# A change to a kernel

A Trainium2 kernel in raw Bass. Each change is traced through the code before it is run; then its result is given, and at the end why.

## The inputs

From the reference program:

~~~python
D_MODEL = 1024
BATCH = 1
SEQ = 256
DEPTH = 2
DEC_BATCH = 8
DEC_SEQ = 8
PAST_LEN = 1024
PAGE_SIZE = 128
N_A_LAYERS = DEPTH // 2
N_B_LAYERS = DEPTH - N_A_LAYERS
POOL_WINDOWS = (2, 4, 8, 16)
N_POOL_GROUPS = len(POOL_WINDOWS)
POOL_GROUP_DIM = D_MODEL // N_POOL_GROUPS
POOL_STATE = max(POOL_WINDOWS) - 1
N_HEADS = 16
HEAD_DIM = D_MODEL // N_HEADS
N_KV_HEADS = 4
HEADS_PER_KV = N_HEADS // N_KV_HEADS
CMP_BLOCK = 32
CMP_STRIDE = 16
CMP_HIDDEN = 2 * HEAD_DIM
SEL_BLOCK = 64
N_SEL = 16
WINDOW = 512
Q_BLOCK = 128
SEL_Q_BLOCK = 64
N_PAGED_SLOTS = 4
ROPE_THETA = 10000.0
SCALE = HEAD_DIM ** -0.5
N_GROUPS = 4
EXPERTS_PER_GROUP = 4
N_EXPERTS = N_GROUPS * EXPERTS_PER_GROUP
D_EXPERT = 512
TOP_K_INNER = 2
EPS = 1e-6
NEG = -1e30
TINY = 1e-30
BIG = 1e4
kernel_name = 'yoco_pool_nsa_hmoe_step'
~~~

The reference program's inputs, by name, type and shape:

~~~text
x_prompt: float32 [1, 256, 1024]
x_sample: float32 [8, 8, 1024]
state_pool: float32 [1, 8, 15, 1024]
cache_kv: float32 [80, 128, 4, 4, 64]
page_table: int32 [8, 8]
state_win: float32 [8, 512, 2, 4, 64]
norm_mix: float32 [2, 1024]
norm_ffn: float32 [2, 1024]
pool_w: float32 [1, 4, 256, 256]
pool_scale: float32 [1, 1024]
kv_norm: float32 [1024]
w_kv: float32 [1024, 1536]
k_norm: float32 [3, 64]
cmp_pe: float32 [2, 32, 64]
cmp_w1: float32 [2, 2048, 128]
cmp_b1: float32 [2, 128]
cmp_w2: float32 [2, 128, 64]
w_qg: float32 [1, 1024, 1072]
q_norm: float32 [1, 64]
w_o: float32 [1, 1024, 1024]
router_group: float32 [2, 1024, 4]
router_expert: float32 [2, 1024, 16]
w_gate_up: float32 [2, 16, 1024, 1024]
w_down: float32 [2, 16, 512, 1024]
~~~

## The kernel

This version passes the check below. Parts that the changes do not touch are left out, as marked.

~~~python
import math
from contextlib import ExitStack, contextmanager
import concourse.bass as bass
from concourse import mybir
F32 = mybir.dt.float32
F32R = mybir.dt.float32r
I32 = mybir.dt.int32
ALU = mybir.AluOpType
ACT = mybir.ActivationFunctionType
AX = mybir.AxisListType
P = 128
D = 1024
KD = D // P
SEQ, NSEQ, STEPS = 256, 8, 8
NEWTOK = NSEQ * STEPS
TOK = SEQ + NEWTOK
TILE_ROWS = (P, P, NEWTOK)
NT = len(TILE_ROWS)
PAST, PAGE = 1024, 128
NPAGE = PAST // PAGE
WIN = 512
# ... lines 22 to 25 left out
HD, NH, NKV = 64, 16, 4
HPG = NH // NKV
CHUNK = 16
HID = 2 * HD
NCP = SEQ // CHUNK - 1
NCS = PAST // CHUNK - 1
SELB = 64
NSB = PAST // SELB + 1
NE, NG, EPG, FE = 16, 4, 4, 512
CAP = 64
# ... lines 36 to 50 left out
class Map:
    WKV, WQG = 0, 12288
    HEADS = 20864
    KVROWS = HEADS + NT * 24 * HD
    WINROWS = KVROWS + NT * 4 * NKV * HD
# ... lines 56 to 64 left out
    KTN = KTP + 2 * 2 * SEQ
    VP = KTN + 2 * 2 * NEWTOK
    GS = VP + 2 * 2 * NKV * 3 * HD
    CKP = GS + 3 * NSEQ
# ... lines 69 to 76 left out
    PE = 45152
    VNEW = 18700
    SMALL = VNEW + NKV * HD
    GATEL = SMALL + 256
    RAW = (34384, 40528, 25360, 40528, 25360)
    SEL = (19216, 34384)
# ... lines 83 to 90 stand in the diff
    GIVEN = 44640
    WO = tuple(40528 + k * D for k in range(4)) + tuple(34384 + k * D for k in range(4))
    PTC = HEADS
    PTP = PTC + 2 * NKV * P + NKV * HD
    PP = 25088
class Steps:
    def __init__(self, eng, sem, base=0):
        self.eng, self.sem, self.n, self.base = eng, sem, 0, base
    def add(self, ins):
        ins.then_inc(self.sem, 1)
        self.n += 1
        self.eng.wait_ge(self.sem, self.base + self.n)
def build(nc, I, O):
    with ExitStack() as ctx:
        def sb(name, shape, dtype=F32):
            return ctx.enter_context(nc.sbuf_tensor(name, shape, dtype))
        M = {}
# ... lines 108 to 112 left out
        M["pages"] = sb("page_ids", [1, NSEQ * NPAGE], I32)
# ... lines 114 to 116 left out
        M["ps"] = [ctx.enter_context(nc.psum_tensor(f"bank{i}", [P, 512], F32)) for i in range(8)]
# ... lines 118 to 149 left out
def new_sem(nc, M, name):
    M["sems"].append(nc.alloc_semaphore(name))
# ... lines 152 to 156 left out
def const(M, name, rows=P):
    table, at, w = CONST[name]
    return M[table][0:rows, at:at + w]
def row_sums(act, scratch, stat, src, summed, rooted, scaled):
    for i, rows in enumerate(TILE_ROWS):
        act.activation(scratch[0:rows, :], src[0:rows, i, :], ACT.Square,
                       accum_out=stat[0:rows, i:i + 1]).then_inc(summed, 1)
        act.wait_ge(summed, i + 1)
    act.wait_ge(scaled, 1)
# ... lines 166 to 169 left out
    A, at = M["A"], 6 * D
# ... lines 171 to 174 left out
class Ahead:
    FREE = 10
    def __init__(self, nc, M):
        words = M["ring"][:, :, :, :].rearrange("p r a n -> p (r a n)")
        at = lambda unit, n: words[:, unit * 2 * D:unit * 2 * D + n]
        self.W1 = at(self.FREE + 4, 4096).rearrange("p (k h i n) -> p k h i n", k=2, h=2, i=8)
        self.RAW = [at(u, 4096).rearrange("p (g k n) -> p g k n", g=NPAGE, k=2) for u in (self.FREE + 2, self.FREE)]
        self.last = at(self.FREE, 512).rearrange("p (k n) -> p k n", k=2)
# ... lines 183 to 186 left out
        self.hidden, self.copied = new_sem(nc, M, "ahead_hidden_ready"), new_sem(nc, M, "ahead_hidden_copied")
# ... lines 188 to 195 left out
    def hide(self, nc, pe, M, lo, hi):
        for q in range(lo, hi):
            s, kind, half, part = q // 8, q // 4 % 2, q // 2 % 2, q % 2
            if q % 4 == 0:
                if kind == 0:
                    pe.wait_ge(self.raw_in[s], 16 * (NPAGE if s else NPAGE // 2))
                    if s == 0:
                        pe.wait_ge(self.odd_in, 16 * (NPAGE // 2))
                if s == 0:
                    pe.wait_ge(self.w_in[kind], 16)
                else:
                    pe.wait_ge(self.copied, 2 * (s - 1) + kind + 1)
            n = NKV * NPAGE * (PAGE // CHUNK)
            at = M["ps"][6 + kind][:, 1 - half:1 - half + n].rearrange("p (g n c) -> p g n c", g=NKV, n=NPAGE)
            for i in range(4 * part, 4 * part + 4):
                rhs = self.RAW[s % 2][:, :, kind, i * 32:(i + 1) * 32].rearrange("p n (g c) -> p g n c", g=NKV)
                last = pe.matmul(at, self.W1[:, kind, half, i, :], rhs, start=(half + i == 0), stop=(half + i == 8),
                                 skip_group_check=True)
            if q % 4 == 3:
                last.then_inc(self.hidden, 1)
    def copy(self, nc, act, M, m, stage):
        act.wait_ge(self.hidden, m + 1)
        nc.scalar.copy(stage, M["ps"][6 + m % 2][:, 1:257]).then_inc(self.copied, 1)
    def store(self, sp, M, s, stage):
        sp.wait_ge(self.copied, 2 * s + 2)
        sp.dma_start(M["hidden_first"][s], stage).then_inc(self.stored, 16)
def pool_mixer(nc, I, O, M):
    A, H, XT, ps, ahead = M["A"], M["H"], M["XT"], M["ps"], M["ahead"]
    gain, pscale, SP, PM, PW = pool_operands(M)
    XN = A[:, 2 * D:5 * D].rearrange("p (i n) -> p i n", i=NT)
    at = 6 * D + NPOOL * NPM + NPOOL * 2 * GD
# ... lines 227 to 229 left out
    with ExitStack() as ctx:
        sem = lambda n: new_sem(nc, M, n)
# ... lines 232 to 235 left out
        cleared, summed, scaled, rooted = sem("stats_cleared"), sem("pool_summed"), sem("pool_scaled"), sem("pool_rooted")
# ... lines 237 to 241 left out
        def _(sp):
# ... lines 243 to 251 left out
            sp.dma_start(gain, I["norm_mix"][0:1, :].broadcast_to([P, D])).then_inc(gain_in, 16)
# ... lines 253 to 255 left out
            sp.dma_start(pscale, I["pool_scale"][0:1, :].broadcast_to([P, D])).then_inc(scale_in, 16)
# ... lines 257 to 272 left out
        def _(act):
# ... lines 274 to 276 left out
            for n, i in enumerate((0, 2)):
                rows = TILE_ROWS[i]
                act.wait_ge(x_in[i], 16)
                act.activation(scratch[0:rows, :], H[0:rows, i, :], ACT.Square, accum_out=stat[0:rows, i:i + 1]).then_inc(summed, 1)
                act.wait_ge(summed, n + 1)
            act.wait_ge(scaled, 1)
# ... lines 283 to 287 left out
        def _(dve):
# ... lines 289 to 295 left out
            dve.wait_ge(summed, 2)
            V.tensor_scalar(stat[:, 4:4 + NT], stat[:, 0:NT], 1.0 / D, EPS, ALU.mult, ALU.add).then_inc(scaled, 1)
# ... lines 298 to 304 left out
            for i, rows in enumerate(TILE_ROWS):
                for half in range(2):
                    dve.wait_ge(projected, 2 * i + half + 1)
                    cols = slice(half * 512, half * 512 + 512)
                    st.add(V.tensor_tensor(prod[0:rows, cols], ps[2 + (2 * i + half) % 4][0:rows, :],
                                           pscale[0:rows, cols], ALU.mult))
                    V.tensor_tensor(H[0:rows, i, cols], H[0:rows, i, cols], prod[0:rows, cols], ALU.add).then_inc(added, 1)
# ... lines 312 to 341 left out
def row_rstd(nc, dve, st, stat, summed, scaled, rooted, width):
    dve.wait_ge(summed, NT)
    nc.vector.tensor_scalar(stat[:, 4:4 + NT], stat[:, 0:NT], 1.0 / width, EPS, ALU.mult, ALU.add)\
        .then_inc(scaled, 1)
# ... lines 346 to 348 left out
NF = FE // P
# ... lines 350 to 355 left out
BATCH = 8
# ... lines 357 to 369 left out
        e, at, src = 2 * pair + j // 4, 2 * P * (j % 4), I["w_gate_up"]
    else:
        e, at, src = 2 * pair + j % 2, 2 * P * ((j - KD) // 2), I["w_down"]
# ... lines 373 to 389 left out
def ffn_front(nc, I, M, R, layer):
    H, XT, ps, stat, XP = M["H"], M["XT"], M["ps"], M["stat"], R["xp"]
# ... lines 392 to 394 left out
    ident, first, ahead = const(M, "ident"), const(M, "first"), M["ahead"]
    T = router_tables(R)
    with ExitStack() as ctx:
        sem = lambda n: new_sem(nc, M, f"front{layer}_" + n)
        summed, scaled, rooted, chain = sem("summed"), sem("scaled"), sem("rooted"), sem("chain")
        high, low, turned, by_dve, by_act = (sem("high_ready"), sem("low_ready"), sem("turned"), sem("copied_by_dve"),
                                             sem("copied_by_act"))
        columns, lt_ready = sem("logit_columns_ready"), sem("logit_columns_copied")
# ... lines 403 to 422 left out
        def _(act):
            def square_rows(n, i):
                rows = TILE_ROWS[i]
                act.activation(scratch[0:rows], H[0:rows, i, :], ACT.Square, accum_out=stat[0:rows, i:i + 1]).then_inc(summed, 1)
                act.wait_ge(summed, n + 1)
# ... lines 428 to 430 left out
            def copy_turned(i):
                rows = TILE_ROWS[i]
                act.wait_ge(turned, 2 * i + 2)
# ... lines 434 to 445 left out
            act.wait_ge(scaled, 1)
# ... lines 447 to 458 left out
        def _(pe):
            def turn(i):
                rows = TILE_ROWS[i]
                for half in range(2):
# ... lines 463 to 466 left out
                    last.then_inc(turned, 1)
# ... lines 468 to 503 left out
        def _(dve):
# ... lines 505 to 507 left out
            def copy_turned(i):
                rows = TILE_ROWS[i]
                dve.wait_ge(turned, 2 * i + 1)
# ... lines 511 to 514 left out
            dve.wait_ge(summed, 2)
            V.tensor_scalar(stat[:, 4:4 + NT], stat[:, 0:NT], 1.0 / D, EPS, ALU.mult, ALU.add).then_inc(scaled, 1)
# ... lines 517 to 523 left out
            cols = ps[1][:, 0:32 * NT].rearrange("p (i n) -> p i n", i=NT)[:, :, 0:NG + NE]
            wide = lambda i, j, r: stat[r, 12 + i:12 + j].unsqueeze(2).broadcast_to([r.stop, j - i, NG + NE])
            V.tensor_tensor(T["L"][:, 0:2], cols[:, 0:2], wide(0, 2, slice(0, P)), ALU.mult).then_inc(groups, 1)
# ... lines 527 to 578 left out
    at, T = [0], {}
# ... lines 580 to 596 left out
def router_weights(nc, dve, M, R, exp_in, exp_out, ready, listed, chain):
    V, T = nc.vector, router_tables(R)
    st = Steps(dve, chain)
# ... lines 600 to 602 left out
    V.tensor_tensor(T["gsub"], lg, T["gbest"].broadcast_to([P, NT, NG]), ALU.subtract).then_inc(exp_in, 1)
# ... lines 604 to 640 left out
def moe(nc, I, O, M, R, layer):
    H, ps, XP, RW = M["H"], M["ps"], R["xp"], M["ring"]
    ident, slots = const(M, "ident"), const(M, "slots")
# ... lines 644 to 646 left out
    with ExitStack() as ctx:
# ... lines 648 to 656 left out
        sem = lambda n: new_sem(nc, M, f"moe{layer}_{n}")
# ... lines 658 to 675 left out
        DG = part(end + (KD + 2 * NF) * TOK, NT, P)
# ... lines 677 to 683 left out
        def over_list(eng, n, body, before=None, behind=None):
# ... lines 685 to 743 left out
        def _(pe):
# ... lines 745 to 788 left out
            def turn_scatter(p):
                cols = slice((2 * p % BATCH) * CAP, (2 * p % BATCH + 2) * CAP)
# ... lines 791 to 840 left out
            if layer == 0:
                early_hidden.hide(nc, pe, M, 16, 24)
                pe.wait_ge(early_hidden.copied, 6)
# ... lines 844 to 1010 left out
def view(M, at, *dims):
    n = 1
    for d in dims:
        n *= d
    names = "abcd"[:len(dims)]
    if at < Map.UPPER:
        assert at + n <= Map.UPPER
        v = M["arena"][:, KD * TOK + at:KD * TOK + at + n]
    else:
        v = M["A"][:, at - Map.UPPER:at - Map.UPPER + n]
    if len(dims) == 1:
        return v
    return v.rearrange(f"p ({' '.join(names)}) -> p {' '.join(names)}", **dict(zip(names, dims)))
# ... lines 1024 to 1034 left out
def project(nc, I, O, M):
    XT, XT2, ps, stat = M["XT"], view(M, Map.XT2, KD, TOK), M["ps"], M["stat"]
# ... lines 1037 to 1050 left out
    orders = [range(NC)] * (NT - 1) + [(1, 2, 3, 4, 0, 5)]
    def place(i, m):
        n = i * NC + m
        return (ps[n % 8], slice(0, P)) if i < NT - 1 else (ps[4 + m // 2], slice(m % 2 * NEWTOK, m % 2 * NEWTOK + NEWTOK))
    heads_from = [NC] * (NT - 1) + [4]
    KV4, WN2 = view(M, Map.KVROWS, NT, 4, NKV * HD), view(M, Map.WINROWS, NT, 2, NKV * HD)
# ... lines 1057 to 1063 stand in the diff
        rows = TILE_ROWS[i]
        src, at = ((HEADS, 8), (QR, 0))[which]
        a = at + 2 * HPG * j + 2 * h
        return src[0:rows, i, a:a + 2, :].rearrange("p g d -> p (g d)")
    def key_pair(br, i, j):
        rows = TILE_ROWS[i]
        src = KV4[0:rows, i, 2] if br == 0 else WN2[0:rows, i, 0]
        return src[:, j * P:(j + 1) * P]
    batches = []
    for i in range(2):
        for which in range(2):
            for j in range(2):
                batches.append(([query_pair(which, i, j, h) for h in range(HPG)], P,
                                QT[which][:, j, :, i * P:(i + 1) * P]))
        batches.append(([key_pair(br, i, j) for br in range(2) for j in range(2)], P, KTP[:, :, i * P:(i + 1) * P]))
    for which in range(2):
        for j in range(2):
            batches.append(([query_pair(which, 2, j, h) for h in range(HPG)], NEWTOK, QS[which][:, j]))
    batches.append(([key_pair(br, 2, j) for br in range(2) for j in range(2)], NEWTOK, KTN))
    NB = len(batches)
    LATE = 10
    with ExitStack() as ctx:
        sem = lambda n: new_sem(nc, M, "proj_" + n)
        weights_in, gains_in = M["weights_in"], sem("gains_landed")
        product, copied, parts = sem("product_ready"), sem("product_copied"), sem("part_copied")
        squared, scaled, rooted = sem("squares_ready"), sem("mean_ready"), sem("root_ready")
        gained = sem("gains_entered")
        chain, roped, kv_stored, stored = sem("chain"), sem("rows_roped"), sem("prompt_rows_stored"), M["rows_stored"]
        turned, by_dve, by_act = sem("batch_turned"), sem("batch_copied_by_dve"), sem("batch_copied_by_act")
        zeroed, gl, gsum = sem("zeroed"), sem("gate_rows_spread"), sem("gates_summed")
        summed, mean, root, scale_in = sem("row_squares_summed"), sem("row_means"), sem("row_roots"), sem("row_scales_ready")
# ... lines 1095 to 1098 left out
        def _(sp):
# ... lines 1100 to 1103 left out
            for lo, hi, src in ((0, 4, I["k_norm"][1:2, :]), (4, 8, I["k_norm"][2:3, :]), (8, 24, I["q_norm"][0:1, :])):
                sp.dma_start(GAIN[:, lo:hi, :], src.unsqueeze(1).broadcast_to([1, hi - lo, HD])
                             .broadcast_to([P, hi - lo, HD])).then_inc(gains_in, 16)
# ... lines 1107 to 1110 left out
            sp.dma_start(O["new_win_sample"][:, 0:WIN - STEPS], I["state_win"][:, STEPS:WIN]).then_inc(stored, 16)
# ... lines 1112 to 1114 left out
            for i in range(NT):
                if i == 2:
# ... lines 1117 to 1119 left out
                    sp.wait_ge(turned, 1)
# ... lines 1121 to 1132 left out
        def _(pe):
# ... lines 1134 to 1147 left out
            for i in range(NT - 1):
                for c in orders[i]:
# ... lines 1150 to 1160 left out
                    if n >= 8:
                        pe.wait_ge(copied, n - 7)
# ... lines 1163 to 1167 left out
            pe.wait_ge(copied, 8)
# ... lines 1169 to 1176 left out
            for n, (srcs, w, dst) in enumerate(batches):
                if n == 0:
                    pe.wait_ge(copied, 2 * NC)
# ... lines 1180 to 1188 left out
                last.then_inc(turned, 1)
            pe.wait_ge(gl, 3)
            pe.wait_ge(copied, NT * NC)
# ... lines 1192 to 1200 left out
        def _(act):
            def square_heads(i, rows, flat):
                act.wait_ge(copied, i * NC + heads_from[i])
                act.wait_ge(parts, 2 * (i + 1))
                if i:
                    act.wait_ge(scaled, i)
                act.activation(SQ[0:rows].rearrange("p h d -> p (h d)"), flat, ACT.Square).then_inc(squared, 1)
                act.wait_ge(scaled, i + 1)
                act.activation(stat[0:rows, 16:40], stat[0:rows, 40:64], ACT.Sqrt).then_inc(rooted, 1)
            for i, rows in enumerate(TILE_ROWS):
                act.activation(scratch[0:rows, :], H[0:rows, i, :], ACT.Square, accum_out=stat[0:rows, i:i + 1]).then_inc(summed, 1)
                act.wait_ge(summed, i + 1)
# ... lines 1213 to 1215 left out
            for i, rows in enumerate(TILE_ROWS):
# ... lines 1217 to 1223 left out
                for m, c in enumerate(orders[i]):
# ... lines 1225 to 1228 left out
                    for last, (dst, at) in zip((len(dests[c]) == 1, True), dests[c]):
# ... lines 1230 to 1233 left out
                        act.activation(dst, src, ACT.Copy, scale=stat[r, 12 + i:13 + i]).then_inc(copied if last else parts, 1)
                if heads_from[i] == NC:
                    square_heads(i, rows, flat)
            act.wait_ge(copied, NT * NC)
            act.activation(gates[:, :, :], gates[:, :, :], ACT.Sigmoid).then_inc(parts, 1)
            for n in list(range(LATE)) + list(range(LATE + 1, len(batches), 2)):
                act.wait_ge(turned, n + 1)
                copy_batch(n, True).then_inc(by_act, 1)
        @block.vector
        def _(dve):
            V = nc.vector
            st = Steps(dve, chain)
            def copy_rows(m, T, gi, done):
# ... lines 1247 to 1249 left out
                V.tensor_tensor(T[:, 4 * half:4 * half + 4, i * P:i * P + rows],
                                ps[4 + m % 4][:, 0:4 * rows].rearrange("p (k t) -> p k t", k=4),
                                gT[:, gi, 4 * half:4 * half + 4].unsqueeze(2).broadcast_to([P, 4, rows]), ALU.mult).then_inc(done, 1)
# ... lines 1253 to 1263 left out
            for i, rows in enumerate(TILE_ROWS):
# ... lines 1265 to 1267 left out
                V.tensor_scalar(stat[r, 40:64], stat[r, 16:40], 1.0 / HD, EPS, ALU.mult, ALU.add).then_inc(scaled, 1)
# ... lines 1269 to 1271 left out
                st.add(V.tensor_tensor(x, x, stat[r, 40:64].unsqueeze(2).broadcast_to([rows, 24, HD]), ALU.mult))
# ... lines 1273 to 1275 left out
                c = cos[r, i].unsqueeze(1).broadcast_to([rows, 24, HD // 2])
                s = sin[r, i].unsqueeze(1).broadcast_to([rows, 24, HD // 2])
                dst = [(0, 4, KV[r, i, 2 * KW:3 * KW].rearrange("p (g d) -> p g d", g=NKV)),
                       (4, 8, WN[r, i, 0:KW].rearrange("p (g d) -> p g d", g=NKV)), (8, 24, QR[r, i])]
                for lo, first, second, op in ((0, x1, x2, ALU.subtract), (HD // 2, x2, x1, ALU.add)):
                    st.add(V.tensor_tensor(t1[r], first, c, ALU.mult))
                    st.add(V.tensor_tensor(t2[r], second, s, ALU.mult))
                    for m, (a, b, d) in enumerate(dst):
# ... lines 1284 to 1290 left out
            for br in range(3):
                V.tensor_tensor(GL[0:NEWTOK, br], gates[0:NEWTOK, 2, br * NH:(br + 1) * NH].unsqueeze(2)
                                .broadcast_to([NEWTOK, NH, STEPS]),
                                stepsel.unsqueeze(1).broadcast_to([NEWTOK, NH, STEPS]), ALU.mult).then_inc(gl, 1)
            for n in range(LATE, len(batches), 2):
                dve.wait_ge(turned, n + 1)
                copy_batch(n, False).then_inc(by_dve, 1)
# ... lines 1298 to 1304 stand in the diff
            nc.gpsimd.memset(view(M, Map.QBN, 4 * 2 * P), 0.0)
            nc.gpsimd.memset(view(M, Map.W2, 2 * 3 * HD), 0.0)
            nc.gpsimd.memset(view(M, Map.CVP, NKV * 3 * HD), 0.0)
            nc.gpsimd.memset(view(M, Map.VP, 2 * 2 * NKV * 3 * HD), 0.0).then_inc(zeroed, 1)
            pool.wait_ge(zeroed, 1)
            for i in range(2):
                nc.gpsimd.tensor_copy(VP[:, i, 0, :, HD:2 * HD], KV4[:, i, 3].rearrange("p (g d) -> p g d", g=NKV))
                nc.gpsimd.tensor_copy(VP[:, i, 1, :, HD:2 * HD], WN2[:, i, 1].rearrange("p (g d) -> p g d", g=NKV))
def small_operands(M):
    return M["kgain"][:, :], view(M, Map.PE + 32, 2), view(M, Map.PE, 2, 2, 8)
def page_id(sp, I, M, b, pg, name):
    return sp.value_load(M["pages"][0:1, bass.ds(b * NPAGE + pg, 1)], min_val=0, max_val=I[name].shape[0] - 1)
HIDDEN_HERE = tuple(b for b in range(NSEQ) if b not in HIDDEN_FIRST)
def load_raw_pages(sp, I, M, b, n):
    RAW, s = view(M, Map.RAW[n], NPAGE, 2 * 256), n % 2
    for pg in range(NPAGE):
        which = page_id(sp, I, M, b, pg, "pages_raw")
        sp.dma_start(RAW[:, pg], I["pages_raw"][bass.ds(which, 1)].rearrange("a p n -> p (a n)")).then_inc(M["raw_in"][s], 16)
def load_sequence(sp, I, M, b, s):
    W, S = view(M, Map.SEL[s] + NPAGE * 512, 4 * WIN), view(M, Map.SEL[s], NPAGE, 512)
    sp.dma_start(W[:, 0:2 * WIN], I["win_keysT"][bass.ds(b, 1)].rearrange("a p n -> p (a n)")).then_inc(M["sequence_in"][s], 16)
    sp.dma_start(W[:, 2 * WIN:].rearrange("p (k n) -> p k n", k=WIN // P),
                 I["state_win"][bass.ds(b, 1), :, 1].rearrange("a (k p) g d -> p (a k) (g d)", p=P))\
        .then_inc(M["sequence_in"][s], 16)
    for pg in range(NPAGE):
        which = page_id(sp, I, M, b, pg, "pages_sel")
        sp.dma_start(S[:, pg], I["pages_sel"][bass.ds(which, 1)].rearrange("a p n -> p (a n)")).then_inc(M["sequence_in"][s], 16)
def queries_of(nc, QS, QB, b, s, done):
    for par in range(2):
        half = slice(par * HD, (par + 1) * HD)
# ... lines 1335 to 1341 left out
class PromptHeads:
    BANKS = (0, 1, 2, 7)
    def __init__(self, nc, M):
        self.nc, self.ps = nc, M["ps"]
        self.QR, self.KT = view(M, Map.QRT, 2, HPG, SEQ), view(M, Map.KTP, 2, 2, SEQ)
        self.PP, self.sm = view(M, Map.PP, 4, 2, SEQ), view(M, Map.SMALL, 2, 16)
        self.causal = const(M, "causal").rearrange("p (t k) -> p t k", t=2)
        sem = lambda n: new_sem(nc, M, "attp_" + n)
        self.score, self.masked, self.negmax, self.expd = (sem("scores_ready"), sem("scores_masked"), sem("negmax_ready"),
                                                           sem("exp_ready"))
        self.turned = sem("probs_turned")
# ... lines 1353 to 1368 left out
    def before(self, dve, u):
        t, heads = self.pairs[u]
        s, K = u % 2, P * (t + 1)
        V = self.nc.vector
        for x in range(2):
            n = 2 * u + x
            dve.wait_ge(self.score, n + 1)
            if n >= 4:
                dve.wait_ge(self.turned, n - 3)
            for br in range(2):
                y = 2 * x + br
                V.tensor_tensor_reduce(self.PP[:, n % 4, br, 0:K], self.ps[self.BANKS[n % 4]][:, br * K:(br + 1) * K],
                                       self.causal[:, t, 0:K], 1.0, -3e38, ALU.add, ALU.max,
                                       self.sm[:, s, 8 + y:9 + y]).then_inc(self.masked, 1)
        dve.wait_ge(self.masked, 4 * (u + 1))
        V.tensor_scalar(self.sm[:, s, 0:4], self.sm[:, s, 8:12], -SCALE, None, ALU.mult).then_inc(self.negmax, 1)
    def exps(self, act, u):
# ... lines 1386 to 1388 left out
        for x in range(2):
            for br in range(2):
                y = 2 * x + br
                pp = self.PP[:, (2 * u + x) % 4, br, 0:K]
                act.activation(pp, pp, ACT.Exp, bias=self.sm[:, s, y:y + 1], scale=SCALE,
                               accum_out=self.sm[:, s, 4 + y:5 + y]).then_inc(self.expd, 1)
def samples(nc, I, O, M, prompt):
    ps, OT = M["ps"], M["XT"]
# ... lines 1397 to 1400 left out
    RP, HIDP = view(M, Map.PT, 2, 8, NKV + 1, CHUNK), view(M, Map.PROW[1], 2, NKV, NCP)
    SQP, RSP = view(M, Map.PROW[1] + 128, 2, NCP), view(M, Map.PROW[1] + 160, 2, NCP)
    CKP, CVP, CKD = view(M, Map.CKP, 2, CHUNK), view(M, Map.CVP, NKV, 3 * HD), view(M, Map.CKD, 2, 2, CHUNK)
    RAW = [view(M, at, NPAGE, 2, 256) for at in Map.RAW]
    HIDB, GIVEN = view(M, Map.HIDB, 2, 256), view(M, Map.GIVEN, 2, 256)
    NB = NCS + 1
# ... lines 1407 to 1413 stand in the diff
    WB = [view(M, at + NPAGE * 512, 4 * WIN) for at in Map.SEL]
# ... lines 1415 to 1421 stand in the diff
    PTC, CV4 = view(M, Map.PTC, 2, NKV, P), view(M, Map.PTC + 2 * NKV * P, NKV, HD)
    cadd = const(M, "cmpadd").rearrange("p (t k) -> p t k", t=2)
    cmul = const(M, "cmpmul").rearrange("p (t k) -> p t k", t=2)
# ... lines 1425 to 1433 stand in the diff
        rturned, rcopied, placed, rhidden, biased = (sem("rows_turned"), sem("rows_copied"), sem("position_placed"),
                                                     sem("rows_hidden_ready"), sem("bias_ready"))
        rgelu, rcv, rsq, rss, rmean, rroot, rdone = (sem("rows_gelu_ready"), sem("rows_cv_ready"),
                                                          sem("rows_ck_squared"), sem("rows_ck_summed"), sem("rows_mean_ready"),
# ... lines 1438 to 1441 left out
        squared, ss, mean, root, ckt = (sem("ck_squared"), sem("ck_summed"), sem("mean_ready"), sem("root_ready"),
                                        sem("ckT_ready"))
        qbn, cscore, cneg, cexp, prob = (sem("plain_queries_ready"), sem("cmp_scores_ready"), sem("cmp_negmax_ready"),
                                         sem("cmp_exp_ready"), sem("cmp_probs_ready"))
# ... lines 1446 to 1453 stand in the diff
        blocked = sem("compressed_keys_on_diagonal")
        spread, padded = sem("prompt_cmp_values_spread"), sem("prompt_cmp_pad_cleared")
        oturned, out, chain, cleared = sem("out_turned"), sem("out_copied"), sem("chain"), sem("mask_ends_cleared")
# ... lines 1457 to 1461 left out
        def _(sp):
# ... lines 1463 to 1465 left out
            for b in range(NSEQ):
                sp.dma_start(O["new_win_sample"][b, WIN - STEPS:WIN].rearrange("t s g d -> t (s g d)"),
# ... lines 1468 to 1480 left out
            for i in range(2, NSEQ):
# ... lines 1482 to 1484 left out
                sp.wait_ge(summed, i - 1)
# ... lines 1486 to 1503 left out
        def _(pe):
# ... lines 1505 to 1537 left out
            def hide(b, kind, half, lo, hi):
                bank, n = ps[5 + kind], HIDDEN_HERE.index(b)
                if half == 0 and lo == 0:
                    if kind == 0:
                        pe.wait_ge(raw_in[n % 2], 16 * NPAGE * (n // 2 + 1))
# ... lines 1543 to 1545 left out
                for i in range(lo, hi):
                    rhs = RAW[n][:, :, kind, i * 32:(i + 1) * 32].rearrange("p n (g c) -> p g n c", g=NKV)
                    last = pe.matmul(at, W1[:, kind, half, i, :], rhs, start=(half + i == 0), stop=(half + i == 8),
                                     skip_group_check=True)
# ... lines 1550 to 1571 left out
            def compressed_scores(b):
# ... lines 1573 to 1579 left out
                for j in range(2):
                    last = pe.matmul(ps[3][:, CSC], QBN[:, b % 2, j, :], CKT[:, j, :], start=(j == 0), stop=(j == 1))
                last.then_inc(cscore, 1)
            def group_sums(b):
                pe.wait_ge(prob, b + 1)
                pe.matmul(ps[3][:, POOL], headsum, PRC, start=True, stop=True).then_inc(pooled, 1)
            def scores(b):
                s = b % 2
                pe.wait_ge(qbr, 4 * b + 4)
                pe.wait_ge(sequence_in[s], 16 * (NPAGE + 2) * (b // 2 + 1))
                if b:
                    pe.wait_ge(masked, 4 * b)
                def groups(at, keys):
                    for g in range(NKV):
                        r = slice(g * GQ, (g + 1) * GQ)
                        last = pe.matmul(at[r, :], QBR[:, s, g // 2, r], keys(g // 2), start=True, stop=True)
                    return last
                for bank in range(2):
                    groups(ps[bank][:, :], lambda j: SEL[s][:, 4 * bank:4 * bank + 4, j * PAGE:(j + 1) * PAGE]).then_inc(score, 1)
                if b:
                    pe.wait_ge(expd, 4 * b)
                groups(ps[2][:, 0:WIN], lambda j: WB[s][:, j * WIN:(j + 1) * WIN]).then_inc(score, 1)
                if b:
                    pe.wait_ge(own, b)
                pe.wait_ge(summed_up, b + 1)
# ... lines 1605 to 1625 stand in the diff
            def values(b):
                s = b % 2
                pe.wait_ge(copied, 4 * b + 4)
                pe.wait_ge(masked, 4 * b + 4)
# ... lines 1630 to 1649 stand in the diff
                pe.wait_ge(masked, 4 * min(b + 2, NSEQ))
                pe.transpose(ps[3][0:HD, TURN], OWN, ident).then_inc(oturned, 1)
            def prompt_scores():
                pe.wait_ge(gelu, 2 * NSEQ)
# ... lines 1654 to 1661 left out
            def turn_prompt():
                pe.wait_ge(pprob, 1)
                pe.wait_ge(padded, 1)
                for t in (1, 0):
                    for g in range(NKV):
                        last = pe.transpose(ps[5 + t][:, g * P:(g + 1) * P],
                                            PCM[:, t, g * HPG:(g + 1) * HPG, :].rearrange("p h c -> p (h c)"), ident)
# ... lines 1669 to 1678 left out
            for i in ROUNDS[1:]:
# ... lines 1680 to 1689 left out
                if i == ROUNDS[-1]:
                    pe.wait_ge(masked, 4 * NSEQ - 2)
                    prompt.scores(pe, 0)
                    pe.wait_ge(expd, 4 * NSEQ - 3)
# ... lines 1694 to 1733 left out
        def _(act):
# ... lines 1735 to 1764 left out
            def compressed_exp(b):
                act.wait_ge(cneg, b + 1)
                act.activation(PRC, ps[3][:, CSC], ACT.Exp, bias=cm[:, 0:1], scale=SCALE).then_inc(cexp, 1)
            def softmax(b):
                s = b % 2
                act.wait_ge(negmax, b + 1)
                for n, dst, src, br in ((5, slice(WCOL, NCOL), ps[2][:, 0:WIN], 1),
# ... lines 1772 to 1774 left out
                    act.activation(PR[s][:, dst], src, ACT.Exp, bias=sm[:, s, br:br + 1], scale=SCALE,
                                   accum_out=sm[:, s, n:n + 1]).then_inc(expd, 1)
            def copy_turned(b, q):
                act.wait_ge(turned, 4 * b + q + 1)
                turns = ps[turn_bank(b, q)]
                if b and q == 0:
                    act.wait_ge(summed, b)
                if q < 3:
                    A.copy(PT[:, 4 * q:4 * q + 4, :].rearrange("p m t -> p (m t)"), turns[:, :]).then_inc(copied, 1)
                else:
                    A.copy(PT[:, 12, :], turns[:, 0:P])
                    A.copy(PT[0:NCS, 13, :], turns[0:NCS, P:2 * P]).then_inc(copied, 1)
# ... lines 1787 to 1814 left out
            act.wait_ge(summed, NSEQ - 1)
# ... lines 1816 to 1819 left out
        def _(dve):
# ... lines 1821 to 1837 left out
            def finish_rows():
# ... lines 1839 to 1849 left out
                for par in range(2):
                    r = slice(par * HD, (par + 1) * HD)
                    V.tensor_copy(CKD[r, :, par, 0:NCP], CKP[r, :, 0:NCP]).then_inc(blocked, 1)
            def maxima(b):
                s = b % 2
                dve.wait_ge(chosen, b + 1)
                if b >= 2:
                    dve.wait_ge(turned, 4 * (b - 1))
                for bank, at in ((0, 8), (1, 12)):
                    dve.wait_ge(score, 4 * b + bank + 1)
                    V.tensor_tensor_reduce(
                        PR[s][:, bank * 512:(bank + 1) * 512].rearrange("p (k c) -> p k c", c=SELB),
                        ps[bank][:, :].rearrange("p (k c) -> p k c", c=SELB),
                        sm[:, s, 16 + 8 * bank:24 + 8 * bank].unsqueeze(2).broadcast_to([P, 8, SELB]),
                        1.0, -3e38, ALU.add, ALU.max, sm[:, s, at:at + 1]).then_inc(masked, 1)
# ... lines 1865 to 1867 left out
                V.tensor_tensor(PR[s][:, NEW:WCOL].rearrange("p (r t) -> p r t", r=2),
                                ps[3][:, NEWB].rearrange("p (r t) -> p r t", r=2),
                                newmask[:, b:b + 1, :].broadcast_to([P, 2, NEWTOK]), ALU.add).then_inc(masked, 1)
                dve.wait_ge(masked, 4 * b + 3)
                st.add(V.tensor_reduce(sm[:, s, 9:10], ps[2][:, 0:WIN], AX.X, ALU.max))
                dve.wait_ge(masked, 4 * b + 4)
                st.add(V.tensor_reduce(sm[:, s, 10:12], PR[s][:, NEW:WCOL].rearrange("p (r t) -> p r t", r=2), AX.X, ALU.max))
                st.add(V.tensor_tensor(sm[:, s, 8:9], sm[:, s, 8:9], sm[:, s, 12:13], ALU.max))
                st.add(V.tensor_tensor(sm[:, s, 8:10], sm[:, s, 8:10], sm[:, s, 10:12], ALU.max))
                V.tensor_scalar(sm[:, s, 0:2], sm[:, s, 8:10], -SCALE, None, ALU.mult).then_inc(negmax, 1)
            def scales(b):
                s = b % 2
                dve.wait_ge(expd, 4 * b + 4)
# ... lines 1881 to 1890 stand in the diff
                    src = ps[3][0:HD, TURN].rearrange("p (k r t) -> p k r t", r=2, t=STEPS)[:, :, par, :]
                    V.tensor_copy(OT[par * HD:(par + 1) * HD, :, SEQ + b * STEPS:SEQ + (b + 1) * STEPS], src).then_inc(out, 1)
            def take_second_layer(b):
                dve.wait_ge(cv, b + 1)
                if b >= 2:
                    dve.wait_ge(summed, b - 1)
                V.tensor_copy(CV[0:NB, b % 2, :], CVB).then_inc(cv_out, 1)
# ... lines 1898 to 1906 left out
            def compressed_weights(b):
                dve.wait_ge(cscore, b + 1)
                st.add(V.tensor_reduce(cm[:, 1:2], ps[3][:, P:P + NCS], AX.X, ALU.max))
                V.tensor_scalar(cm[:, 0:1], cm[:, 1:2], -SCALE, None, ALU.mult).then_inc(cneg, 1)
                dve.wait_ge(cexp, b + 1)
                st.add(V.tensor_reduce(cm[:, 2:3], PRC[:, 0:NCS], AX.X, ALU.add))
# ... lines 1913 to 1915 left out
                V.tensor_scalar(PC[:, b % 2, :], PRC, GS[:, 0, b:b + 1], None, ALU.mult)
            def copy_own(b):
                dve.wait_ge(summed, b + 1)
                if b:
# ... lines 1920 to 1926 stand in the diff
                pg = ps[3][:, P + NB + 4:P + NB + 4 * (NSB - 2)].rearrange("p (j o) -> p j o", o=4)
                prev = ps[3][:, P + NB + 3:P + NB + 3 + 4 * (NSB - 3)].rearrange("p (j o) -> p j o", o=4)[:, :, 0]
                st.add(V.tensor_reduce(SCORE, pg, AX.X, ALU.add))
                V.tensor_tensor(SCORE, SCORE, prev, ALU.add).then_inc(summed_up, 1)
# ... lines 1931 to 1934 left out
                V.tensor_scalar(sm[:, s, 17:17 + NSB - 3], iota, cm[:, 5:6], NEG, ALU.is_equal, ALU.mult).then_inc(chosen, 1)
            wide = lambda v: v.unsqueeze(3).broadcast_to([P, 2, NH, NCP])
            pc = PCM[:, :, :, 0:NCP]
            def prompt_shift():
# ... lines 1939 to 1941 left out
                st.add(V.tensor_tensor(pc, s, cadd.unsqueeze(2).broadcast_to([P, 2, NH, NCP]), ALU.add))
                st.add(V.tensor_reduce(csm[:, 0], pc, AX.X, ALU.max))
                V.tensor_tensor(pc, pc, wide(csm[:, 0]), ALU.subtract).then_inc(pneg, 1)
            def prompt_weights():
                dve.wait_ge(pexp, 1)
                st.add(V.tensor_tensor(pc, pc, cmul.unsqueeze(2).broadcast_to([P, 2, NH, NCP]), ALU.mult))
# ... lines 1948 to 1952 left out
                dve.wait_ge(summed, NSEQ - 1)
                for h in range(HPG):
                    V.tensor_copy(CV4[32 * h:32 * h + NCP], CVP[0:NCP, :, HD:2 * HD]).then_inc(spread, 1)
            for s in range(2):
                V.memset(sm[:, s, 16:17], 0.0).then_inc(cleared, 1)
                V.memset(sm[:, s, 16 + NSB - 2:32], 0.0).then_inc(cleared, 1)
# ... lines 1959 to 1985 left out
def attend_prompt(nc, I, M, prompt):
    ps, OT, H, gates = M["ps"], M["XT"], M["H"], M["gates"]
    VP = view(M, Map.VP, 2, 2, NKV, 3 * HD)
    PTC, CV4 = view(M, Map.PTC, 2, NKV, P), view(M, Map.PTC + 2 * NKV * P, NKV, HD)
    PTP = view(M, Map.PTP, 4, 4, P)
    OWN = view(M, Map.PTP + 16 * P, 512)
    PP, sm = prompt.PP, prompt.sm
    DG = view(M, Map.PP + 8 * SEQ + 4 * NH * CHUNK + 128, 1, 4, P)
    ident = const(M, "ident")
# ... lines 1995 to 2001 left out
    with ExitStack() as ctx:
        sem = lambda n: new_sem(nc, M, "attp_" + n)
        masked, expd, turned = prompt.masked, prompt.expd, prompt.turned
        scaled, copied, summed, out, chain = (sem("scales_ready"), sem("turned_copied"), sem("values_summed"),
# ... lines 2006 to 2017 left out
        def _(pe):
            def turn(u):
                t, heads = pairs[u]
                pe.wait_ge(scaled, u + 1)
                for x in range(2):
                    n = 2 * u + x
                    if n >= 2:
                        pe.wait_ge(copied, n - 1)
                    for m in range(2 * (t + 1)):
                        br, kt = divmod(m, t + 1)
                        last = pe.matmul(ps[4 + x][:, m * P:(m + 1) * P], PP[:, n % 4, br, kt * P:(kt + 1) * P],
                                         DG[:, 0, 2 * x + br, :], start=True, stop=True)
                    last.then_inc(turned, 1)
            def values(u):
                t, heads = pairs[u]
                pe.wait_ge(copied, 2 * u + 2)
                if u:
                    pe.wait_ge(out, 2 * u)
                for m in range(2 * (t + 1)):
                    br, kt = divmod(m, t + 1)
# ... lines 2038 to 2044 left out
                last.then_inc(summed, 1)
# ... lines 2046 to 2094 left out
        def _(act):
            def copy_turned(u):
                t, heads = pairs[u]
                w = 2 * (t + 1)
                for x in range(2):
                    n = 2 * u + x
                    act.wait_ge(turned, n + 1)
                    if x == 0 and u >= 2:
                        act.wait_ge(summed, u - 1)
                    nc.scalar.copy(PTP[:, n % 4, 0:w, :].rearrange("p m q -> p (m q)"), ps[4 + x][:, 0:w * P]).then_inc(copied, 1)
            for u in range(NP):
# ... lines 2106 to 2108 left out
                if u == 4:
                    act.wait_ge(product, 1)
                    nc.scalar.copy(OWN[0:NEWTOK, :], ps[3][HD:2 * HD, :]).then_inc(shifted, 1)
        @block.vector
        def _(dve):
            V = nc.vector
            st = Steps(dve, chain)
            def after(u):
                t, (a, b) = pairs[u]
                s = u % 2
                dve.wait_ge(expd, 4 * (u + 1))
# ... lines 2120 to 2123 left out
                if u:
                    dve.wait_ge(turned, 2 * u)
                V.tensor_tensor(DG[:, 0], ident.unsqueeze(1).broadcast_to([P, 4, P]),
                                sm[:, s, 12:16].unsqueeze(2).broadcast_to([P, 4, P]), ALU.mult).then_inc(scaled, 1)
            def copy_out(u):
                t, heads = pairs[u]
                dve.wait_ge(summed, u + 1)
# ... lines 2131 to 2133 left out
            def add(src, tile, rows, half):
                hv = H[0:rows, tile, half * 512:(half + 1) * 512]
                V.tensor_tensor(hv, src, hv, ALU.add).then_inc(added, 1)
# ... lines 2137 to 2162 left out
        table, at, w = CONST[name]
# ... lines 2164 to 2248 left out
    feed, I, O = {}, {}, {}
# ... lines 2250 to 2252 left out
        I[name] = nc.dram_tensor(f"in_{name}", a.shape, mybir.dt.from_np(a.dtype), kind="ExternalInput").ap()
# ... lines 2254 to 2258 left out
~~~

## The check

Each version is built for the chip and then run in the instruction-level simulator with its race detector on. The run must end, and the outputs must be finite and agree with the reference within bounds. A version can fail by a data race, a semaphore race, a deadlock, NaN or inf, wrong values, a read of memory that it has not written, or a refusal by the build. The simulator fills memory that was never written with NaN and refuses most reads of bytes that still belong to an earlier tile. The race detector takes semaphore waits and drains, with what follows from them, as order. Queue order serves between TensorE's matmuls and transposes, except in the row-tile case below; on another engine it does not order a compute instruction's write after an earlier compute instruction's read, whatever the distance. It also counts as data races, when nothing orders them, two engines on one PSUM bank and 32-partition quadrant, reads included; two matmuls from different row tiles of one tiling mode into one bank and quadrant; and two Pool instructions in which different Q7 cores both read or both write the same 16 partitions, the cores being counted from each operand's start partition. A wait on an engine's compute instruction covers its earlier compute instructions. Most reads of SBUF or PSUM bytes last written under another tensor's name are refused, padding included.

## Change 1, to the kernel above

~~~diff
--- before.py
+++ after.py
@@ -83,8 +83,8 @@
     HIDB = 29456
     CV = HIDB + 2 * 256
     PC = CV + 2 * NKV * HD
-    DIAG = PC + 2 * 64
-    PT = DIAG + 2 * P
+    VNEWW = PC + 2 * 64
+    PT = VNEWW + NKV * HD
     PROW = (QBR + 512, PT + 14 * P)
     CHUNKS = 42512
     UPPER = 34384
@@ -1057,7 +1057,7 @@
     QT = [view(M, Map.QNT, 2, HPG, SEQ), view(M, Map.QRT, 2, HPG, SEQ)]
     QS = [view(M, Map.QSN, 2, HPG, NEWTOK), view(M, Map.QSR, 2, HPG, NEWTOK)]
     KTP, KTN = view(M, Map.KTP, 4, SEQ), view(M, Map.KTN, 4, NEWTOK)
-    VP, VNEW = view(M, Map.VP, 2, 2, NKV, 3 * HD), view(M, Map.VNEW, NKV * HD)
+    VP, VNEW, VNEWW = view(M, Map.VP, 2, 2, NKV, 3 * HD), view(M, Map.VNEW, NKV * HD), view(M, Map.VNEWW, NKV * HD)
     GS, GL = view(M, Map.GS, 3, NSEQ), view(M, Map.GATEL, 3, NH, STEPS)
     ident, stepsel, seqsel = const(M, "ident"), const(M, "stepsel", NEWTOK), const(M, "seqsel", NEWTOK)
     def query_pair(which, i, j, h):
@@ -1298,7 +1298,9 @@
             dve.wait_ge(gsum, 1)
             V.tensor_copy(GS, ps[6][:, 0:3 * NSEQ].rearrange("p (a b) -> p a b", a=3))
             V.tensor_copy(VNEW[0:NEWTOK], KV4[0:NEWTOK, 2, 3])
-            V.tensor_copy(VNEW[NEWTOK:P], WN2[0:NEWTOK, 2, 1])
+            V.memset(VNEW[NEWTOK:P], 0.0)
+            V.memset(VNEWW[0:NEWTOK], 0.0)
+            V.tensor_copy(VNEWW[NEWTOK:P], WN2[0:NEWTOK, 2, 1])
         @block.gpsimd
         def _(pool):
             pool.wait_ge(turned, 1)
@@ -1407,7 +1409,7 @@
     SQ, RS, CKT, PRC = view(M, Map.SQB, 2, NB), view(M, Map.SQB + 128, 2, NB), view(M, Map.CKT, 2, NB), view(M, Map.PRC, NB)
     SCORE, KEY = view(M, Map.SQB + 256, NSB - 3), view(M, Map.SQB + 272, NSB - 3)
     CV, PC = view(M, Map.CV, 2, NKV * HD), view(M, Map.PC, 2, NB)
-    GS, VNEW = view(M, Map.GS, 3, NSEQ), view(M, Map.VNEW, NKV * HD)
+    GS, VNEW, VNEWW = view(M, Map.GS, 3, NSEQ), view(M, Map.VNEW, NKV * HD), view(M, Map.VNEWW, NKV * HD)
     QSN, QBN = view(M, Map.QSN, 2, HPG, NEWTOK), view(M, Map.QBN, 2, 2, P)
     QSR, QBR = view(M, Map.QSR, 2, HPG, NEWTOK), view(M, Map.QBR, 2, 2, P)
     SEL = [view(M, at, NPAGE, 512) for at in Map.SEL]
@@ -1415,7 +1417,7 @@
     KTN = view(M, Map.KTN, 2, 2, NEWTOK)
     NEW, WCOL = PAST, PAST + 2 * NEWTOK
     NCOL = WCOL + WIN
-    PR, PT, DG = [view(M, at, NCOL) for at in Map.PROW], view(M, Map.PT, 14, P), view(M, Map.DIAG, 2, P)
+    PR, PT = [view(M, at, NCOL) for at in Map.PROW], view(M, Map.PT, 14, P)
     sm, cm, OWN = view(M, Map.SMALL, 2, 32), view(M, Map.SMALL + 64, 16), view(M, Map.SMALL + 128, HD)
     QN, PCM = view(M, Map.QNT, 2, HPG, SEQ), view(M, Map.PP + 8 * SEQ, 2, NH, 2 * CHUNK)
     csm = view(M, Map.PP + 8 * SEQ + 4 * NH * CHUNK, 3, 2, NH)
@@ -1425,9 +1427,10 @@
     ident, blockones, headsum, iota = const(M, "ident"), const(M, "blockones"), const(M, "headsum"), const(M, "iota")
     newmask, winmask = const(M, "newmask").rearrange("p (b t) -> p b t", b=NSEQ), const(M, "winmask")
     NBLK, NCH, GQ = NKV * NB, NCP + 1, HPG * STEPS
-    NEWB, CSC, POOL, TURN, SUM = slice(0, P), slice(P, P + NB), slice(P + NB, 2 * P), slice(2 * P, 3 * P), slice(3 * P, 3 * P + HD)
+    NEWB, CSC, POOL, TURN = slice(0, P), slice(P, P + NB), slice(P + NB, 2 * P), slice(2 * P, 3 * P)
+    SUMS = [slice(4 * P - (3 - n) * HD, 4 * P - (2 - n) * HD) for n in range(3)]
     CKB, SSB, CVB = ps[7][:, 0:2 * NB], ps[7][:, 2 * NB:4 * NB], ps[7][0:NB, 4 * NB:4 * NB + NKV * HD]
-    TILES = [(t * P, P, 0) for t in range(NPAGE)] + [(NEW, P, None)] + [(WCOL + t * P, P, 1) for t in range(WIN // P)]
+    TILES = [t * P for t in range(NPAGE)] + [NEW] + [WCOL + t * P for t in range(WIN // P)]
     with ExitStack() as ctx:
         sem = lambda n: new_sem(nc, M, "smp_" + n)
         w_in, rows_in, small_in = M["cmp_weights_in"], M["cmp_rows_in"], sem("second_weights_landed")
@@ -1446,8 +1449,7 @@
         pooled, summed_up, chosen = sem("group_sums_ready"), sem("block_sums_ready"), sem("blocks_chosen")
         qbr, score, masked, negmax, expd = (sem("roped_queries_ready"), sem("scores_ready"), sem("scores_masked"),
                                             sem("negmax_ready"), sem("exp_ready"))
-        scaled, turned, copied, summed, own = (sem("scales_ready"), sem("probs_turned"), sem("turned_copied"),
-                                               sem("values_summed"), sem("own_values_copied"))
+        turned, copied, summed, own = sem("probs_turned"), sem("turned_copied"), sem("values_summed"), sem("own_values_copied")
         pscore, pneg, pexp, pprob, pturned, pcopied = (sem("prompt_cmp_scores_ready"), sem("prompt_cmp_shifted"),
                                                        sem("prompt_cmp_exp_ready"), sem("prompt_cmp_probs_ready"),
                                                        sem("prompt_cmp_turned"), sem("prompt_cmp_copied"))
@@ -1605,21 +1607,14 @@
                 groups(ps[3][:, NEWB], lambda j: KTN[:, :, j, :]).then_inc(score, 1)
             def turn(b, q):
                 turns = ps[turn_bank(b, q)]
-                if q == 0:
-                    pe.wait_ge(scaled, b + 1)
+                if q % 2 == 0:
+                    pe.wait_ge(expd, 4 * b + 2 + q)
                 if 4 * b + q > 4 * (NSEQ - 2):
                     pe.wait_ge(copied, 4 * b + q - 1)
                 elif 4 * b + q:
                     pe.wait_ge(copied, 4 * b + q)
-                for m, (at, w, br) in enumerate(TILES[4 * q:4 * q + 4]):
-                    cols = slice(m * P, (m + 1) * P)
-                    if br is None:
-                        for x in range(2):
-                            last = pe.matmul(turns[x * NEWTOK:(x + 1) * NEWTOK, cols],
-                                             PR[b % 2][:, at + x * NEWTOK:at + (x + 1) * NEWTOK], DG[:, x, :],
-                                             start=True, stop=True)
-                    else:
-                        last = pe.matmul(turns[:, cols], PR[b % 2][:, at:at + w], DG[:, br, :], start=True, stop=True)
+                for m, at in enumerate(TILES[4 * q:4 * q + 4]):
+                    last = pe.transpose(turns[:, m * P:(m + 1) * P], PR[b % 2][:, at:at + P], ident)
                 if q == 3:
                     last = pe.transpose(turns[0:NCS, P:2 * P], PC[:, b % 2, 0:NCS], ident)
                 last.then_inc(turned, 1)
@@ -1630,20 +1625,18 @@
                 pe.wait_ge(cexp, min(b + 2, NSEQ))
                 if b:
                     pe.wait_ge(out, 2 * b)
-                for t in range(14):
-                    if t < NPAGE:
-                        v = SEL[s][:, t, 2 * PAGE:]
-                    elif t == NPAGE:
-                        v = VNEW
-                    elif t < 13:
-                        at = 2 * WIN + (t - NPAGE - 1) * NKV * HD
-                        v = WB[s][:, at:at + NKV * HD]
-                    else:
-                        v = CV[0:NCS, s, :]
-                    k = NCS if t == 13 else P
-                    for g in range(NKV):
-                        r = slice(g * GQ, (g + 1) * GQ)
-                        last = pe.matmul(ps[3][r, SUM], PT[0:k, t, r], v[:, g * HD:(g + 1) * HD], start=(t == 0), stop=(t == 13))
+                selected = [(t, slice(0, P), SEL[s][:, t, 2 * PAGE:]) for t in range(NPAGE)]
+                selected.append((NPAGE, slice(0, P), VNEW))
+                window = [(NPAGE, slice(0, P), VNEWW)]
+                for t in range(WIN // P):
+                    at = 2 * WIN + t * NKV * HD
+                    window.append((NPAGE + 1 + t, slice(0, P), WB[s][:, at:at + NKV * HD]))
+                for n, tiles in enumerate((selected, window, [(13, slice(0, NCS), CV[0:NCS, s, :])])):
+                    for m, (t, k, v) in enumerate(tiles):
+                        for g in range(NKV):
+                            r = slice(g * GQ, (g + 1) * GQ)
+                            last = pe.matmul(ps[3][r, SUMS[n]], PT[k, t, r], v[:, g * HD:(g + 1) * HD], start=(n + m == 0),
+                                             stop=(m == len(tiles) - 1), skip_group_check=True)
                 last.then_inc(summed, 1)
             def turn_out(b):
                 pe.wait_ge(own, b + 1)
@@ -1881,10 +1874,6 @@
                 st.add(V.tensor_tensor(sm[:, s, 8:10], sm[:, s, 4:6], sm[:, s, 6:8], ALU.add))
                 st.add(V.reciprocal(sm[:, s, 10:12], sm[:, s, 8:10]))
                 st.add(V.tensor_tensor(sm[:, s, 12:14], sm[:, s, 10:12], GS[:, 1:3, b], ALU.mult))
-                if b:
-                    dve.wait_ge(turned, 4 * b)
-                V.tensor_tensor(DG, ident.unsqueeze(1).broadcast_to([P, 2, P]),
-                                sm[:, s, 12:14].unsqueeze(2).broadcast_to([P, 2, P]), ALU.mult).then_inc(scaled, 1)
             def copy_out(b):
                 dve.wait_ge(oturned, b + 1)
                 for par in range(2):
@@ -1920,7 +1909,10 @@
                     dve.wait_ge(oturned, b)
                 if b + 2 < NSEQ + 1:
                     dve.wait_ge(pooled, b + 2)
-                V.tensor_copy(OWN, ps[3][:, SUM]).then_inc(own, 1)
+                s = b % 2
+                st.add(V.tensor_scalar(OWN, ps[3][:, SUMS[0]], sm[:, s, 12:13], None, ALU.mult))
+                st.add(V.scalar_tensor_tensor(OWN, ps[3][:, SUMS[1]], sm[:, s, 13:14], OWN, ALU.mult, ALU.add))
+                V.tensor_tensor(OWN, ps[3][:, SUMS[2]], OWN, ALU.add).then_inc(own, 1)
             def choose(b):
                 s = b % 2
                 dve.wait_ge(pooled, b + 1)
~~~

### Trace

1. The hunks in order.
- Map: `DIAG` (256 words) becomes `VNEWW` (`NKV * HD` = 256 words), and `PT` follows it.
- `project`: gains a view `VNEWW`. The window's new values move from `VNEW[64:128]` to `VNEWW[64:128]`, with two memsets.
- `samples`: gains the same view, and `DG` goes.
- Bank 3: `SUM` becomes three slices `SUMS`. `TILES` keeps column starts only.
- Semaphores: `scaled` goes.
- `turn`: waits on `expd`, and plain transposes replace the matmuls against `DG`.
- `values`: three accumulations in bank 3.
- `scales`: the wait on `turned` and the `DG` write go.
- `copy_own`: three VectorE instructions, of which the first two use `sm[:, s, 12:14]`.

2. Addresses. `HIDB` 29456, `CV` 29968, `PC` 30480, `VNEWW` 30480 + 128 = 30608, `PT` 30864, `PROW[1]` 32656, end 34320. Nothing moves, and `UPPER` is 34384. `DG` was rewritten for every b, but `VNEWW` must survive all of `samples`. Does a printed range touch 30608..30864? `SEL[0]` is 19216..25360 and `RAW[2]` 25360..29456. `HIDB` ends at 29968, `CV` at 30480 and `PC` at 30608. `RP` starts at 30864 and `HIDP` at 32656. `PP` runs 25088..27136, `PCM` to 28160, and the later `DG` of `attend_prompt` to 28800. None touches it. Any user of the name `Map.DIAG` would have had to change with the map.

3. The write in `project`. `WN2` occupies 28544..30080, so source and destination are apart. Could 30608 hold row data still being read, such as `QR`? That map line is left out. The writes follow `dve.wait_ge(gsum, 1)`. PE issues the gate sums after all batches, and the Trainium skill's tensor engine page says matmuls complete in program order, so PE's reads of rows are over. PE's `pe.wait_ge(gl, 3)` also carries the earlier VectorE work. Pool reads `KV4` and `WN2` only. The memsets and copies cover disjoint bytes: `VNEW[0:64]`, `VNEW[64:128]`, `VNEWW[0:64]`, `VNEWW[64:128]`. All 128 partitions of both are written, in the same arena tensor, before `samples`.

4. Tile 8. `PR` columns 1024..1151 hold 64 new selected scores, then 64 new window scores. Transposed, partitions 0..63 are selected and 64..127 window. `VNEW` has values below and zeros above; `VNEWW` is the opposite. Each product over K = 128 adds only the right half, and the other half is exp times 0, which is finite.

5. `turn` waits. For b = 0: q = 0 waits `expd` ≥ 2, q = 2 waits ≥ 4. For b = 3: 14 and 16. For b = 7: 30 and 32. The q = 0 and q = 1 turns read columns 0..1023, while q = 2 reads the new tile and window tiles. Does the second exp cover columns 0..1023? The first printed entry is `(5, slice(WCOL, NCOL), ps[2]...)`; the other entries are left out. `pe.wait_ge(expd, 4 * NSEQ - 3)` (29, the first exp of b = 7) agrees with window first. The second entry cannot be confirmed, so nothing is charged against it. From q = 2 on, all four exps are complete.

6. `PC[:, b % 2]` is written without an increment by `compressed_weights(b)`, and `scaled` used to cover it before turn q = 3. What covers it now? The later `choose(b)` increments `summed_up`, and PE's `scores(b)` waits `summed_up` ≥ b + 1. The wait covers the earlier VectorE write, so this closes.

7. The removed `dve.wait_ge(turned, 4 * b)`. Did it also protect `PC[(b+1) % 2]`, which turn(b-1, 3) reads? PE's fourth group in `scores(b)` comes after `pe.wait_ge(own, b)`, which needs `values(b-1)`, which needs all turns of b-1. `maxima(b)` reads the result of that group in `ps[3][:, NEWB]`, so VectorE has learnt of turned 4b before `scales(b)`. The removed wait was implied.

8. Bank 3 columns. `SUMS[0]` = 512-192..512-128 = 320..384, `SUMS[1]` = 384..448, `SUMS[2]` = 448..512. `TURN` is 256..384, so `SUMS[0]` shares 320..384 with it. Is anything live overwritten? `values(b)` waits `out` ≥ 2b, so the b-1 turn has been copied out. `turn_out(b)` waits `own` ≥ b + 1, which follows all three reads. For b = 0 nothing is in `TURN`; for b = 7, `out` ≥ 14. `POOL` ends at 256. The sharing is separated in time.

9. Accumulation flags. For each g, only n = 0, m = 0 starts. The skill's PSUM page says a start clears the bits over the bank on the quadrants written. Each g writes 32 partitions, its own quadrant. At n = 1, m = 0 the bits of columns 384..447 are clear, so it overwrites and later tiles add; n = 2 does likewise. No other PE start stands inside the loops. `skip_group_check=True` is given, as `hide` already does. Trips per g: 9, 5 and 1. Tile indexes: selected 0..8, window 8 then 9..12, compressed 13 with K = 63. All 14 tiles are used and tile 8 twice.

10. Bank 3 between engines. Does anything read it while `values(b)` writes? `maxima(b)` is covered by `masked` ≥ 4b + 4, the compressed reads by `cexp`, `choose(b)` by `summed_up`, and `copy_out(b-1)` by `out`. `copy_own(b)` starts after `summed` and `pooled`, as before, and `own` comes after its last read. The turning bank in `turn_bank` is left out, so whether `scaled` also protected the second bank from n = 25 on cannot be read; the printed `copied` waits are unchanged.

11. `copy_own` arithmetic. `sm` 12 is gate over sum for selected, 13 for window, and `PC` already carries gate 0. OWN = S0·sm12 + S1·sm13 + S2, equal to the former sum. Rows are queries both in `PR` and in the output of `values`, so the per-partition scalar fits. Each instruction has one PSUM input and `OWN` in SBUF, fp32, which is legal. The first two go through `st.add`, so the in-place reads are ordered; `oturned` ≥ b precedes the first write.

12. Are `sm` 12 and 13 intact at `copy_own(b)`? `maxima` writes column 12, but of its own s. `maxima(b+1)` uses the other half. `maxima(b+2)` comes later, because `scores(b+1)` needs `own(b)` for its last group, and both reads of `sm` are awaited by `st.add`. Is `scales(b)` before `copy_own(b)` on VectorE? The old chain scaled, turned, copied, summed would have deadlocked otherwise, and the calls are not changed; its last write is awaited. `prompt.sm` overlaps only words 0..31: unit 0 writes 0..11 and unit 1 writes within 16..27, never 12 or 13; b = 7 reads words 44 and 45.

13. Weighing. No fault is found in the printed lines. The riskiest access is `SUMS[0]` inside `TURN`, closed by `pe.wait_ge(out, 2 * b)` and `pe.wait_ge(own, b + 1)`. What remains open is the order of the exps and `turn_bank`, both left out; a fault there would be a data race. The forecast is a pass.

Verdict before the run: it passes the check (chance of passing: 83 in 100).

### Result

The version passed the check. It also gave the right result on a Trainium2 chip.

## Why change 1 passed

A near version failed with a data race:

~~~text
PsumBankConflict: PSUM bank conflict (core 0): PE WRITE(bank3) and the earlier PE WRITE(bank3) both use PSUM bank 3, partitions 0-31, and nothing orders them: the earlier instruction is PE instruction #1287 and engine PE is only synchronized with PE instructions through #1252. PSUM collision: two Tensor Engine matmuls from different row tiles (stationary operands at SBUF partitions 0 and 64, tiling mode 64x32) write the same PSUM bank quadrant (partitions 0-31 and 0-31) without ordering. The PE array runs different row tiles of one tiling mode concurrently; on trn2 this is NRT error 1004 (PSUM_COLLISION) at 4 or more fp32 columns per matmul and silently wrong sums at 1-2 columns.
[cut]
~~~

From that version to this one (the hunks that bear on the fault; 2 others are left out):

~~~diff
--- before.py
+++ after.py
@@ -84,6 +84,6 @@
     CV = HIDB + 2 * 256
     PC = CV + 2 * NKV * HD
-    DIAG = PC + 2 * 64
-    PT = DIAG + 2 * P
+    VNEWW = PC + 2 * 64
+    PT = VNEWW + NKV * HD
     PROW = (QBR + 512, PT + 14 * P)
     CHUNKS = 42512
@@ -1299,5 +1299,7 @@
             V.tensor_copy(GS, ps[6][:, 0:3 * NSEQ].rearrange("p (a b) -> p a b", a=3))
             V.tensor_copy(VNEW[0:NEWTOK], KV4[0:NEWTOK, 2, 3])
-            V.tensor_copy(VNEW[NEWTOK:P], WN2[0:NEWTOK, 2, 1])
+            V.memset(VNEW[NEWTOK:P], 0.0)
+            V.memset(VNEWW[0:NEWTOK], 0.0)
+            V.tensor_copy(VNEWW[NEWTOK:P], WN2[0:NEWTOK, 2, 1])
         @block.gpsimd
         def _(pool):
@@ -1625,6 +1627,6 @@
                     pe.wait_ge(out, 2 * b)
                 selected = [(t, slice(0, P), SEL[s][:, t, 2 * PAGE:]) for t in range(NPAGE)]
-                selected.append((NPAGE, slice(0, NEWTOK), VNEW[0:NEWTOK]))
-                window = [(NPAGE, slice(NEWTOK, P), VNEW[NEWTOK:P])]
+                selected.append((NPAGE, slice(0, P), VNEW))
+                window = [(NPAGE, slice(0, P), VNEWW)]
                 for t in range(WIN // P):
                     at = 2 * WIN + t * NKV * HD
~~~

The fragile place is the tile of new tokens. Its transposed probabilities hold selected rows in partitions 0..63 and window rows in 64..127, and each half now belongs to a different sum in bank 3. The near version cut K: `PT[0:64]` with `VNEW[0:NEWTOK]`, then `PT[64:128]` with `VNEW[NEWTOK:P]`. For one g, both matmuls write the same 32 partitions of bank 3, at `SUMS[0]` and `SUMS[1]`, from stationary operands at partitions 0 and 64. With 32 stationary columns that is the message's mode 64x32. Its pair is likely the last selected and the first window matmul of g = 0, with no wait between them.

The rule is in the message and in the Trainium skill's PSUM page: two TensorE writes from different row tiles of one tiling mode into one bank and quadrant collide. Disjoint columns do not help, and queue order does not serve.

The passing lines keep `slice(0, P)` for both, with `VNEW` and `VNEWW`. Each matmul spans all rows, and the zeroed half, written by the two memsets, adds nothing. The compressed tile has K = 63 from partition 0, so no stationary operand in `values` starts at 64. Before the change a single sum read the full `VNEW` over K = 128.

The trace in hindsight. The forecast was right. Step 4 came nearest: it showed that full K = 128 with zero halves gives the right sums. It treated this as arithmetic only. No step asked about row tiles, and step 13 ranked `SUMS[0]` inside `TURN` as the riskiest access instead. Steps 5 and 10 left open the order of the exps and `turn_bank`, on lines not printed; the run found no race in either. Step 12 inferred the VectorE call order from the old chain, which is sound because those calls are not changed.

To carry over. When a tile's partition halves are sent to two accumulations in one PSUM bank and quadrant, check the start partition and K of each stationary operand; zero-padded values over full K keep the two in one row tile.
